# A change to a kernel

A Trainium2 kernel in Tile. Each change is traced through the code before it is run; then its result is given, and at the end why.

## The inputs

From the reference program:

~~~python
D_MODEL = 1024
BATCH = 1
SEQ = 2048
DEPTH = 1
N_MEM = 256
MIX_WIDTH = D_MODEL
CONV_WIDTH = MIX_WIDTH // 2
CONV_GROUPS = 8
CONV_K = 3
GLA_HEADS = 4
GLA_DV = (MIX_WIDTH - CONV_WIDTH) // GLA_HEADS
GLA_DK = GLA_DV // 2
GLA_K_TOTAL = GLA_HEADS * GLA_DK
GLA_V_TOTAL = GLA_HEADS * GLA_DV
GLA_LOWRANK = 16
GLA_GATE_NORM = 16.0
GLA_CHUNK = 64
XA_HEADS = 4
XA_HEAD_DIM = D_MODEL // XA_HEADS
D_FF = 4 * D_MODEL
EPS = 1e-6
SPLITS = [CONV_WIDTH, CONV_WIDTH, CONV_WIDTH,
          GLA_K_TOTAL, GLA_K_TOTAL, GLA_V_TOTAL, GLA_V_TOTAL,
          GLA_LOWRANK, GLA_LOWRANK]
W_IN_COLS = int(sum(SPLITS))
kernel_name = "hybrid_conv_gla_memxattn_encoder_block"
_drawn_inputs = setup_inputs
def setup_inputs(seed: int = 0) -> dict:
    key = jax.random.key(seed)
    ks = jax.random.split(key, 24)
    L, D = DEPTH, D_MODEL
    nrm = lambda k, shape, fan_in: jax.random.normal(k, shape, jnp.float32) * (fan_in ** -0.5)
    gain = lambda k, shape: 1.0 + 0.01 * jax.random.normal(k, shape, jnp.float32)
    bias = lambda k, shape: 0.1 * jax.random.normal(k, shape, jnp.float32)
    return {
        "x": jax.random.normal(ks[0], (BATCH, SEQ, D), jnp.float32),
        "mem": jax.random.normal(ks[1], (BATCH, N_MEM, D), jnp.float32),
        "mix_norm": gain(ks[2], (L, D)),
        "w_in": nrm(ks[3], (L, D, W_IN_COLS), D),
        "conv_w": nrm(ks[4], (L, CONV_K, CONV_WIDTH), CONV_K),
        "conv_norm": gain(ks[5], (L, CONV_WIDTH)),
        "w_af": nrm(ks[6], (L, GLA_LOWRANK, GLA_K_TOTAL), GLA_LOWRANK),
        "b_af": bias(ks[7], (L, GLA_K_TOTAL)),
        "w_ab": nrm(ks[8], (L, GLA_LOWRANK, GLA_K_TOTAL), GLA_LOWRANK),
        "b_ab": bias(ks[9], (L, GLA_K_TOTAL)),
        "gla_norm": gain(ks[10], (L, GLA_DV)),
        "w_out": nrm(ks[11], (L, MIX_WIDTH, D), MIX_WIDTH),
        "xa_norm": gain(ks[12], (L, D)),
        "mem_norm": gain(ks[13], (L, D)),
        "w_xq": nrm(ks[14], (L, D, D), D),
        "w_xkv": nrm(ks[15], (L, D, 2 * D), D),
        "w_xo": nrm(ks[16], (L, D, D), D),
        "mlp_norm": gain(ks[17], (L, D)),
        "w_up": nrm(ks[18], (L, D, D_FF), D),
        "w_down": nrm(ks[19], (L, D_FF, D), D_FF),
        "final_norm": gain(ks[20], (D,)),
    }
def setup_inputs(seed=0):
    import zlib
    import numpy as np
    out = dict(_drawn_inputs(seed))
    spreads = {}
    factors = {'mix_norm': 4.293,
     'conv_norm': 8.0,
     'b_af': 5.133,
     'b_ab': 4.993,
     'gla_norm': 8.0,
     'xa_norm': 8.0,
     'mem_norm': 8.0,
     'mlp_norm': 7.247,
     'final_norm': 5.925}
    for name, (base, spread) in spreads.items():
        noise = np.random.default_rng([zlib.crc32(name.encode()), seed]).standard_normal(out[name].shape)
        drawn = base * np.exp(spread * noise) if base else spread * noise
        out[name] = __import__('jax').numpy.asarray(drawn.astype(out[name].dtype))
    for name, factor in factors.items():
        out[name] = (out[name] * factor).astype(out[name].dtype)
    return out
~~~

## The kernel

This version passes the check below.

~~~python
from contextlib import ExitStack
import numpy as np
import concourse.bass as bass
import concourse.tile as tile
from concourse import mybir
from concourse._compat import with_exitstack
F32 = mybir.dt.float32
F32R = mybir.dt.float32r
I32 = mybir.dt.int32
AF = mybir.ActivationFunctionType
ALU = mybir.AluOpType
AX = mybir.AxisListType
EngineType = mybir.EngineType
P = 128
S = 2048
D = 1024
KT = D // P
TB = 512
EPS = 1e-6
NMEM = 256
XH = 4
H = 4
FF = 4096
@with_exitstack
def block_kernel(ctx, tc, x, mem, wm, wv, wlg, wlog, wout, wxk, wxv, wxqT, wxo, wup, wdn,
                 vecs, ones, consts, out):
    nc = tc.nc
    cpool = ctx.enter_context(tc.tile_pool(name="cpool", bufs=1))
    big = ctx.enter_context(tc.tile_pool(name="big", bufs=1))
    psp = ctx.enter_context(tc.tile_pool(name="psp", bufs=8, space=bass.MemoryType.PSUM))
    dram = ctx.enter_context(tc.tile_pool(name="dram", bufs=1, space=bass.MemoryType.DRAM))
    NA, NG = 25, 8
    def A4(dt=F32, shape=(P, 1024)):
        return big.tile(list(shape), dt, tag="a", name="a4", bufs=NA)
    def G4(dt=F32, shape=(P, 1024)):
        return big.tile(list(shape), dt, tag="g", name="g4", bufs=NG)
    def ST(dt=F32, shape=(P, 2048)):
        return big.tile(list(shape), dt, tag="st", name="st", bufs=2)
    def RAW(shape=(P, 1024)):
        return big.tile(list(shape), F32, tag="raw", name="raw", bufs=3)
    def CV():
        return big.tile([P, 1028], F32, tag="cv", name="cv", bufs=3)
    def T2(dt=F32, shape=(P, 512)):
        return big.tile(list(shape), dt, tag="t2", name="t2", bufs=7)
    def GT(dt=F32, shape=(P, 512)):
        return big.tile(list(shape), dt, tag="gt", name="gt", bufs=8)
    def SM(n, dt=F32):
        return big.tile([P, 16], dt, tag="sm", name="sm", bufs=11)[:, :n]
    def GS(n, dt=F32):
        return big.tile([P, 16], dt, tag="gs", name="gs", bufs=9)[:, :n]
    def PS(shape=(P, 512)):
        return psp.tile(list(shape), F32, tag="ps", name="ps", bufs=4)
    def PG(shape=(P, 512)):
        return psp.tile(list(shape), F32, tag="pg", name="pg", bufs=4)
    cst = cpool.tile([P, 514], F32, name="cst")
    ident = cst[:, 0:128]
    maskf = cst[:, 128:256].bitcast(I32).unsqueeze(1).broadcast_to([P, 4, P])
    reset = cst[:, 256:512]
    sgn = cst[:, 512:513]
    nsgn = cst[:, 513:514]
    vec = cpool.tile([P, 59], F32, name="vec")
    nc.sync.dma_start(vec, vecs)
    g_mix, g_xa, g_mem, g_mlp = (vec[:, 8 * i:8 * i + 8] for i in range(4))
    g_conv, g_gla, cw, one16 = vec[:, 32:36], vec[:, 36:37], vec[:, 37:49], vec[:, 49:50]
    g_fin, onec = vec[:, 50:58], vec[:, 58:59]
    oneb = cpool.tile([P, 128], F32R, name="oneb")
    one = T2()[:, :P]
    nc.sync.dma_start(one, ones)
    nc.vector.tensor_copy(oneb, one)
    nhalf = cpool.tile([P, 16], F32, name="nhalf")
    nc.vector.memset(nhalf, -0.5)
    zq = [dram.tile([P, S], F32, name=f"zq{i}") for i in range(2)]
    zk = [dram.tile([P, S], F32, name=f"zk{i}") for i in range(2)]
    zv = dram.tile([S, 512], F32, name="zv")
    zg = dram.tile([S, 512], F32, name="zg")
    zy = [dram.tile([P, S], F32, name=f"zy{i}") for i in range(8)]
    zA = dram.tile([D, 1024], F32, name="zA")
    zO = dram.tile([1024, D], F32, name="zO")
    x1d = dram.tile([D, S], F32, name="x1d")
    x2d = dram.tile([D, S], F32, name="x2d")
    def in_order(first, then):
        tc.add_manual_dep(then.ins, first.ins.name,
                          mybir.DependencyInfo(mybir.DependencyClass.NoSync, mybir.DependencyReason.DATA),
                          reason="one table set at a time")
    def split(src, hi, lo):
        mark["act"] = nc.scalar.copy(hi, src)
        nc.vector.tensor_tensor(out=lo, in0=src, in1=hi.bitcast(F32), op=ALU.subtract)
    mark = {}
    def behind(*keys):
        st = ExitStack()
        for k in keys:
            st.enter_context(tc.issue_after(mark[k].ins))
        return st
    def load_w(ap, shape=(P, 1024), T=A4):
        r = RAW(shape)
        mark["dma"] = nc.sync.dma_start(r, ap)
        hi, lo = T(F32R, shape), T(F32R, shape)
        split(r, hi, lo)
        return hi, lo
    def load_st(ap, shape=(P, D)):
        r = RAW(shape)
        nc.sync.dma_start(r, ap)
        w = ST(F32R, (P, 2) + tuple(shape[1:]))
        split(r, w[:, 0], w[:, 1])
        return w[:, 0], w[:, 1]
    def mm3(ps, L, R, first, last):
        (lh, ll), (rh, rl) = L, R
        nc.tensor.matmul(ps, lh, rh, start=first, stop=False)
        nc.tensor.matmul(ps, lh, rl, start=False, stop=False)
        mark["pe"] = nc.tensor.matmul(ps, ll, rh, start=False, stop=last)
    def rstd_of(ss, n, cnt, SM=SM, eng=nc.gpsimd):
        v = SM(n)
        eng.tensor_scalar(out=v, in0=ss, scalar1=1.0 / cnt, scalar2=EPS, op0=ALU.mult, op1=ALU.add)
        r = SM(n)
        nc.gpsimd.tensor_tensor(out=r, in0=v, in1=nhalf[:, :n], op=ALU.pow)
        return r
    def rstd_col(sq, PT):
        m = sq.shape[-1] // P
        ps = PT()
        for i in range(m):
            nc.tensor.matmul(ps[:, i:i + 1], sq[:, i * P:(i + 1) * P], onec, start=True, stop=True)
        return rstd_of(ps[:, :m], m, D, eng=nc.vector)
    def to_rows(rc, PT):
        m = rc.shape[-1]
        r = PT()[:, :m * P]
        for i in range(m):
            nc.tensor.matmul(r[:, i * P:(i + 1) * P], rc[:, i:i + 1].broadcast_to([P, P]), ident,
                             start=True, stop=True)
        return r
    def load_T(src, b, kp, xs):
        for j in range(2):
            kt = 2 * kp + j
            nc.sync.dma_start(xs[:, j], src[kt * P:(kt + 1) * P, b * TB:(b + 1) * TB])
        return xs
    def fold(tiles, SQ, eng):
        acc = None
        for t in tiles:
            sq = SQ()
            nc.scalar.activation(sq, t, AF.Square)
            if acc is None:
                acc = sq
            else:
                eng.tensor_tensor(out=acc, in0=acc, in1=sq, op=ALU.add)
        eng.tensor_tensor(out=acc[:, 0], in0=acc[:, 0], in1=acc[:, 1], op=ALU.add)
        return acc[:, 0]
    A2 = lambda dt=F32: A4(dt, (P, 2, TB))
    def blk_op(blk, kt, c0=0, n=TB):
        hi, lo = blk[kt // 2]
        return hi[:, kt % 2, c0:c0 + n], lo[:, kt % 2, c0:c0 + n]
    def prep_load(src, b, XS):
        return [load_T(src, b, kp, XS(kp)) for kp in range(4)]
    def prep_step(res, gain, r, kp, xt):
        hi, lo = A2(F32R), A2(F32R)
        for j in range(2):
            kt = 2 * kp + j
            nc.vector.scalar_tensor_tensor(out=xt[:, j], in0=xt[:, j], scalar=gain[:, kt:kt + 1], in1=r,
                                           op0=ALU.mult, op1=ALU.mult)
        split(xt, hi, lo)
        res.append((hi, lo))
    save = cpool.tile([P, 4, 8], F32, name="save")
    lr = []
    carry = cpool.tile([64, 8], F32, name="carry")
    def mtiles(tiles, blks, ws=None):
        ws = ws or [load_w(wm[idx]) for idx, _ in tiles]
        for bi, blk in enumerate(blks):
            for w, (_, evac) in zip(ws, tiles):
                ps = PS()
                for kt in range(KT):
                    sl = slice(kt * P, (kt + 1) * P)
                    mm3(ps, (w[0][:, sl], w[1][:, sl]), blk_op(blk, kt), kt == 0, kt == KT - 1)
                evac(bi, ps)
    def qk(hf, blks, ws):
        t0 = hf * 1024
        for pr in range(2):
            for z, idx, sc in ((zk, 2 + pr, 1.0), (zq, pr, 0.125)):
                def ev(bi, ps, z=z, sc=sc):
                    t = T2()
                    nc.scalar.mul(t, ps, sc)
                    nc.sync.dma_start(z[pr][:, t0 + bi * TB:t0 + (bi + 1) * TB], t)
                mtiles([(idx, ev)], blks, ws)
                ws = None
    def token_major(w, blks, t, n):
        ps = PS()[:, :n]
        for kt in range(KT):
            j, k = kt // w[0], kt % w[0]
            mm3(ps, blk_op(blks[t // 4], kt, (t % 4) * P, P), (w[1][j][0][:, k], w[1][j][1][:, k]),
                kt == 0, kt == KT - 1)
        return ps
    def vg_store(hf, t, ps, z, c, func):
        st = T2()[:, :256]
        if func is AF.Copy:
            nc.vector.tensor_copy(st, ps)
        else:
            nc.scalar.activation(st, ps, func)
        tok = hf * 1024 + t * P
        nc.sync.dma_start(z[tok:tok + P, c * 256:(c + 1) * 256], st)
    def vg(hf, blks, cs, meanwhile=None):
        def load(i):
            z, c = cs[i]
            f = load_st if i % 2 else load_w
            return 4, [f(wv[0 if z is zv else 1, c, j], (P, 4, 256)) for j in range(2)]
        w, nxt = None, load(0)
        for i, (z, c) in enumerate(cs):
            w, nxt = nxt, load(i + 1) if i + 1 < len(cs) else None
            for t in range(8):
                ps = token_major(w, blks, t, 256)
                vg_store(hf, t, ps, z, c, AF.Copy if z is zv else AF.Silu)
                if meanwhile:
                    next(meanwhile, None)
    def lr_g(hf, blks):
        lr.append((A4(F32R, (64, 1024)), A4(F32R, (64, 1024))))
        first = [w[32:64, 0:1] for w in lr[hf]]
        if hf == 0:
            for w in first:
                nc.vector.memset(w.bitcast(F32), 0.0)
        else:
            nc.scalar.copy(first[0], carry[32:64, 0:1])
            nc.vector.tensor_tensor(out=first[1], in0=carry[32:64, 0:1], in1=first[0].bitcast(F32), op=ALU.subtract)
        w = 3, [load_w(wlg[:, 3 * j:min(3 * j + 3, KT)], (P, min(3, KT - 3 * j), 288), T=G4) for j in range(3)]
        for b in range(2):
            lt = T2(F32, (P, 4, 64))
            nc.vector.memset(lt, 0.0)
            for t in range(4):
                ps = token_major(w, blks, 4 * b + t, 288)
                vg_store(hf, 4 * b + t, ps[:, 32:288], zg, 0, AF.Silu)
                nc.vector.tensor_copy(lt[:, t].rearrange("p (a b) -> p a b", a=2)[:, :, 0:16],
                                      ps[:, 0:32].rearrange("p (a b) -> p a b", a=2))
            ps = PG()
            for t in range(4):
                nc.tensor.transpose(ps[:64, t * P:(t + 1) * P], lt[:, t], ident)
            c0 = b * TB
            n = TB if b == 0 else TB - 1
            for r0, c1, n in ((0, c0, TB), (32, c0 + 1, n)):
                h_, l_ = (a[r0:r0 + 32, c1:c1 + n] for a in lr[hf])
                nc.scalar.activation(h_, ps[r0:r0 + 32, :n], AF.Identity, bias=one16[r0:r0 + 32])
                nc.vector.scalar_tensor_tensor(out=l_, in0=ps[r0:r0 + 32, :n], scalar=one16[r0:r0 + 32],
                                               in1=h_.bitcast(F32), op0=ALU.add, op1=ALU.subtract)
            if hf == 0 and b == 1:
                nc.vector.tensor_copy(carry[32:64, 0:1], ps[32:64, TB - 1:TB])
    def conv(hf, blks, cs, ws=None, meanwhile=None):
        n0 = 1022 if hf == 0 else 1026
        off = 1 if hf == 0 else 3
        a0 = 0 if hf == 0 else 1022
        def group(c, ws):
            HP, T = CV(), CV()
            if hf == 0:
                nc.vector.memset(HP[:, 0:1], 0.0)
            else:
                nc.vector.tensor_copy(HP[:, 0:3], save[:, c, 0:3])
                nc.vector.memset(HP[:, 1027:1028], 0.0)
            def ev_c(bi, ps):
                nc.scalar.copy(HP[:, off + bi * TB:off + (bi + 1) * TB], ps)
            def ev_u(bi, ps):
                sl = HP[:, off + bi * TB:off + (bi + 1) * TB]
                nc.vector.tensor_tensor(out=sl, in0=ps, in1=sl, op=ALU.mult)
                if bi == 1:
                    taps()
            def taps():
                nc.vector.tensor_scalar_mul(T[:, :n0], HP[:, 0:n0], cw[:, 3 * c:3 * c + 1])
                for tap in (1, 2):
                    nc.vector.scalar_tensor_tensor(out=T[:, :n0], in0=HP[:, tap:tap + n0],
                                                   scalar=cw[:, 3 * c + tap:3 * c + tap + 1],
                                                   in1=T[:, :n0], op0=ALU.mult, op1=ALU.add)
                if hf == 0:
                    nc.vector.tensor_copy(save[:, c, 0:3], HP[:, 1022:1025])
                else:
                    nc.vector.tensor_tensor(out=T[:, 0:2], in0=T[:, 0:2], in1=save[:, c, 4:6], op=ALU.mult)
            held = []
            def ev_b(bi, ps):
                if hf == 0 and c == 3 and bi == 0:
                    held.append(ps)
                    return
                for bj, pb in enumerate(held + [ps], start=bi - len(held)):
                    if hf == 0:
                        n = TB if bj == 0 else TB - 2
                        sl = T[:, bj * TB:bj * TB + n]
                        if bj == 1:
                            nc.vector.tensor_copy(save[:, c, 4:6], pb[:, TB - 2:TB])
                    else:
                        n = TB
                        sl = T[:, 2 + bj * TB:2 + (bj + 1) * TB]
                    nc.vector.tensor_tensor(out=sl, in0=pb[:, :n], in1=sl, op=ALU.mult)
            tiles = [(4 + 3 * c, ev_c), (5 + 3 * c, ev_u), (6 + 3 * c, ev_b)]
            if hf == 0 and c == 3:
                mtiles(tiles, blks)
            else:
                for t in tiles:
                    mtiles([t], blks, ws)
                    ws = None
                    if meanwhile and c == cs[-1]:
                        next(meanwhile, None)
            return T
        for c in cs:
            T = group(c, ws if c == cs[0] else None)
            nc.sync.dma_start(zy[c][:, a0:a0 + n0], T[:, :n0])
    def gla_decay(h, res):
        pr, r0 = h // 2, (h % 2) * 64
        hs = slice(h * P, (h + 1) * P)
        Q, K = [G4(), G4()], [G4(), G4()]
        pm, pe, de = GS(16), GS(16), GS(16)
        res.append((Q, K, de))
        for hf in range(2):
            for bi in range(2):
                ps = PG()
                sl = slice(bi * TB, (bi + 1) * TB)
                mm3(ps, (wlh[:, hs], wll[:, hs]), (lr[hf][0][:, sl], lr[hf][1][:, sl]), True, True)
                nc.scalar.activation(K[hf][:, sl], ps, AF.Abs)
                nc.vector.tensor_scalar_min(Q[hf][:, sl], ps, 0.0)
                yield
        exps = [nc.scalar.activation(K[hf], K[hf], AF.Exp, scale=-1.0) for hf in range(2)]
        yield
        lns = [nc.scalar.activation(K[hf], K[hf], AF.Ln, bias=1.0) for hf in range(2)]
        in_order(exps[1], lns[0])
        yield
        def sums(hf):
            nc.vector.tensor_tensor(out=K[hf], in0=Q[hf], in1=K[hf], op=ALU.subtract)
            for i in range(4):
                sl = slice(i * 256, (i + 1) * 256)
                nc.vector.tensor_tensor_scan(out=Q[hf][:, sl], data0=reset, data1=K[hf][:, sl], initial=0.0,
                                             op0=ALU.mult, op1=ALU.add)
            pv = Q[hf].rearrange("p (c t) -> p c t", t=P)
            m8 = pm[:, 8 * hf:8 * hf + 8].unsqueeze(2)
            nc.vector.tensor_copy(m8, pv[:, :, 63:64])
            nc.vector.tensor_copy(pe[:, 8 * hf:8 * hf + 8].unsqueeze(2), pv[:, :, 127:128])
            nc.vector.tensor_tensor(out=pv[:, :, 0:64], in0=pv[:, :, 0:64], in1=m8.broadcast_to([P, 8, 64]),
                                    op=ALU.subtract)
        def apply(hf):
            e = nc.scalar.activation(K[hf], Q[hf], AF.Exp, scale=nsgn)
            if hf == 0:
                in_order(lns[1], e)
            nc.scalar.activation(Q[hf], Q[hf], AF.Exp, scale=sgn)
            for T, z in ((K[hf], zk), (Q[hf], zq)):
                for bi in range(2):
                    r = GT()
                    c0 = hf * 1024 + bi * TB
                    for o in (0, 64):
                        nc.sync.dma_start(r[o:o + 64], z[pr][r0:r0 + 64, c0:c0 + TB])
                    sl = slice(bi * TB, (bi + 1) * TB)
                    nc.gpsimd.tensor_tensor(out=T[:, sl], in0=T[:, sl], in1=r, op=ALU.mult)
        sums(0)
        yield
        apply(0)
        sums(1)
        yield
        apply(1)
        yield
        nc.vector.memset(de, 0.0)
        nc.vector.tensor_tensor(out=de[0:64, 1:16], in0=pe[0:64, 0:15], in1=pm[0:64, 1:16], op=ALU.add)
        nc.vector.tensor_tensor(out=de[64:128, 0:15], in0=pe[64:128, 0:15], in1=pm[64:128, 1:16], op=ALU.add)
        nc.scalar.activation(de, de, AF.Exp, scale=1.0 / 16.0)
        yield
    def load_v(h, j):
        v = GT(F32, (P, 4, P))
        nc.sync.dma_start(v, zv[j * TB:(j + 1) * TB, h * P:(h + 1) * P].rearrange("(c p) d -> p c d", p=P))
        return v
    def chunk(c):
        return c // 8, slice((c % 8) * P, (c % 8 + 1) * P)
    def gla_states(h, Q, K, de):
        St = ST(F32, (P, 16, P))
        nc.vector.memset(St[0:64, 0], 0.0)
        nc.vector.memset(St[64:128, 15], 0.0)
        kts = [None] * 4
        def keys(j):
            pk = PG((P, 4, P))
            for c in range(4):
                hf, sl = chunk(4 * j + c)
                nc.tensor.transpose(pk[:, c], K[hf][:, sl], ident)
            kts[j] = GT(F32, (P, 4, P))
            nc.scalar.copy(kts[j], pk)
        def upd(j):
            v = load_v(h, j)
            pu = PG((P, 4, P))
            for c in range(4):
                nc.tensor.matmul(pu[:, c], kts[j][:, c], v[:, c], start=True, stop=True)
            c0 = 4 * j
            for r, lo, hi, sh in ((slice(0, 64), c0, min(c0 + 4, 15), 1), (slice(64, 128), max(c0, 1), c0 + 4, -1)):
                eb = de[r, lo + sh:hi + sh].unsqueeze(2).broadcast_to([64, hi - lo, P])
                nc.vector.tensor_tensor(out=St[r, lo + sh:hi + sh], in0=pu[r, lo - c0:hi - c0], in1=eb, op=ALU.mult)
        def scan():
            for i in range(2, 16):
                for r, a, b in ((slice(0, 64), i, i - 1), (slice(64, 128), 15 - i, 16 - i)):
                    nc.vector.scalar_tensor_tensor(out=St[r, a], in0=St[r, b], scalar=de[r, a:a + 1], in1=St[r, a],
                                                   op0=ALU.mult, op1=ALU.add)
        return St, keys, upd, scan
    def gla_out(h, Q, K, St):
        ats, ys = [None] * 4, [None] * 4
        def attn(j):
            pf, pb = PG((P, 4, P)), PG((P, 4, P))
            for c in range(4):
                hf, sl = chunk(4 * j + c)
                nc.tensor.matmul(pf[:, c], K[hf][0:64, sl], Q[hf][0:64, sl], start=True, stop=True)
                nc.tensor.matmul(pb[:, c], K[hf][64:128, sl], Q[hf][64:128, sl], start=True, stop=True)
            at = ats[j] = GT(F32, (P, 4, P))
            nc.scalar.copy(at, pb)
            nc.vector.copy_predicated(at, maskf, pf)
        def outp(j):
            v = load_v(h, j)
            po = PG((P, 4, P))
            for c in range(4):
                hf, sl = chunk(4 * j + c)
                nc.tensor.matmul(po[:, c], Q[hf][:, sl], St[:, 4 * j + c], start=True, stop=False)
                nc.tensor.matmul(po[:, c], ats[j][:, c], v[:, c], start=False, stop=True)
            sg = GT(F32, (P, 4, P))
            nc.sync.dma_start(sg, zg[j * TB:(j + 1) * TB, h * P:(h + 1) * P].rearrange("(c p) d -> p c d", p=P))
            y = ys[j] = GT(F32, (P, 4, P))
            nc.scalar.activation(y, po, AF.Square)
            ss = GS(4)
            nc.vector.tensor_reduce(out=ss, in_=y, op=ALU.add, axis=AX.X)
            r = rstd_of(ss, 4, P, GS)
            nc.vector.tensor_tensor(out=y, in0=po, in1=r.unsqueeze(2).broadcast_to([P, 4, P]), op=ALU.mult)
            nc.gpsimd.tensor_tensor(out=y, in0=y, in1=sg, op=ALU.mult)
        def fin(j):
            pt = PG((P, 4, P))
            for c in range(4):
                nc.tensor.transpose(pt[:, c], ys[j][:, c], ident)
            yt = GT(F32, (P, 4, P))
            nc.scalar.mul(yt, pt, g_gla)
            nc.sync.dma_start(zy[4 + h][:, j * TB:(j + 1) * TB], yt.rearrange("p c t -> p (c t)"))
        return attn, outp, fin
    rmem = cpool.tile([P, NMEM], F32, name="rmem")
    memT = []
    def mem_part(q):
        mt = G4(F32, (P, 4, NMEM))
        nc.sync.dma_start(mt, mem[q * TB:(q + 1) * TB, :].rearrange("(k p) t -> p k t", p=P))
        for j in range(2):
            hi, lo = GT(F32R, (P, 2, NMEM)), GT(F32R, (P, 2, NMEM))
            for i in range(2):
                kt = 4 * q + 2 * j + i
                if q == 0:
                    nc.scalar.activation(hi[:, i], mt[:, 2 * j + i], AF.Copy, scale=g_mem[:, kt:kt + 1])
                else:
                    nc.vector.tensor_scalar_mul(hi[:, i], mt[:, 2 * j + i], g_mem[:, kt:kt + 1])
                nc.vector.scalar_tensor_tensor(out=lo[:, i], in0=mt[:, 2 * j + i], scalar=g_mem[:, kt:kt + 1],
                                               in1=hi[:, i].bitcast(F32), op0=ALU.mult, op1=ALU.subtract)
            memT.append((hi, lo))
        return mt
    def kv_mm(wsrc, h, T, ws=None):
        ps = PS((P, 2, NMEM))
        for j in range(2):
            w = load_w(wsrc[2 * h + j], T=T) if ws is None else ws[j]
            for kt in range(KT):
                sl = slice(kt * P, (kt + 1) * P)
                mh, ml = memT[kt // 2]
                mm3(ps[:, j], (w[0][:, sl], w[1][:, sl]), (mh[:, kt % 2], ml[:, kt % 2]),
                    kt == 0, kt == KT - 1)
        return ps
    def kv_out(ps):
        hi, lo, v = T2(F32R, (P, 2, NMEM)), T2(F32R, (P, 2, NMEM)), T2(F32, (P, 2, NMEM))
        nc.vector.tensor_tensor(out=v, in0=ps, in1=rmem.unsqueeze(1).broadcast_to([P, 2, NMEM]), op=ALU.mult)
        split(v, hi, lo)
        return hi, lo
    def xa_key(h, K, T):
        kh, kl = K
        w = [load_w(wxqT[2 * h + j], T=T) for j in range(2)]
        for dt in range(KT):
            sl = slice(dt * P, (dt + 1) * P)
            ps = PS()
            for j in range(2):
                mm3(ps[:, :NMEM], (w[j][0][:, sl], w[j][1][:, sl]), (kh[:, j], kl[:, j]), j == 0, j == 1)
            st = T2()
            nc.scalar.activation(st[:, :NMEM], ps[:, :NMEM], AF.Copy, scale=g_xa[:, dt:dt + 1])
            nc.sync.dma_start(zA[sl, h * NMEM:(h + 1) * NMEM], st[:, :NMEM])
    def xa_value(h, V, T):
        vh, vl = V
        w = [load_w(wxo[2 * h + j], T=T) for j in range(2)]
        for m in range(2):
            for n in range(2):
                ns = slice(n * TB, (n + 1) * TB)
                ps = PS()
                for j in range(2):
                    mm3(ps, (vh[:, j, m * P:(m + 1) * P], vl[:, j, m * P:(m + 1) * P]),
                        (w[j][0][:, ns], w[j][1][:, ns]), j == 0, j == 1)
                st = T2()
                nc.scalar.copy(st, ps)
                row = h * NMEM + m * P
                nc.sync.dma_start(zO[row:row + P, ns], st)
    def y_tiles(b, kp):
        if b == 2 and kp < 2:
            w = ST(F32R, (P, 2, 2, TB))
            return [(w[:, 0, j], w[:, 1, j]) for j in range(2)]
        if b == 2:
            return [(GT(F32R), GT(F32R)) for j in range(2)]
        T = A4 if b == 1 else G4
        hi, lo = T(F32R, (P, 2, TB)), T(F32R, (P, 2, TB))
        return [(hi[:, j], lo[:, j]) for j in range(2)]
    def rsqrt(vs, rs):
        lns = [nc.scalar.activation(r, v, AF.Ln) for v, r in zip(vs, rs)]
        for j, (v, r) in enumerate(zip(vs, rs)):
            e = nc.scalar.activation(r, r, AF.Exp, scale=-0.5)
            if j == 0:
                in_order(lns[-1], e)
        for v, r in zip(vs, rs):
            t = T2()[:, :r.shape[-1]]
            nc.scalar.activation(t, r, AF.Square)
            nc.vector.tensor_tensor(out=t, in0=t, in1=v, op=ALU.mult)
            nc.vector.tensor_scalar(out=t, in0=t, scalar1=-0.5, scalar2=1.5, op0=ALU.mult, op1=ALU.add)
            nc.vector.tensor_tensor(out=r, in0=t, in1=r, op=ALU.mult)
    def y_load(b, kp):
        y = RAW((P, 2, TB))
        for j in range(2):
            nc.sync.dma_start(y[:, j], zy[2 * kp + j][:, b * TB:(b + 1) * TB])
        sqs = []
        if kp < 2:
            for j in range(2):
                sq, sh, sl = T2(), T2(F32R), T2(F32R)
                nc.scalar.activation(sq, y[:, j], AF.Square)
                split(sq, sh, sl)
                sqs.append((sq, sh, sl))
        return y, sqs
    def y_split(b, kp, y, sqs):
        PT = PS if b == 0 else PG
        vs = []
        for sq, sh, sl in sqs:
            ps = PT()
            nc.tensor.matmul(ps, oneb, sh, start=True, stop=False)
            nc.tensor.matmul(ps, oneb, sl, start=False, stop=True)
            nc.vector.tensor_scalar(out=ps, in0=ps, scalar1=1.0 / 64, scalar2=EPS, op0=ALU.mult, op1=ALU.add)
            vs.append(ps)
        rs = [sq for sq, _, _ in sqs]
        if rs:
            rsqrt(vs, rs)
        for j, r in enumerate(rs):
            c = 2 * kp + j
            nc.vector.scalar_tensor_tensor(out=y[:, j], in0=y[:, j], scalar=g_conv[:, c:c + 1], in1=r,
                                           op0=ALU.mult, op1=ALU.mult)
        res = y_tiles(b, kp)
        for j in range(2):
            split(y[:, j], *res[j])
        return res
    SB = 256
    NS = S // SB
    live = {}
    def xa_in(s, h=None):
        xs = []
        h = [(G4(F32R, (P, 4, SB)), G4(F32R, (P, 4, SB))) for q in range(2)] if h is None else h
        for q in range(2):
            xt = RAW((P, 4, SB)) if q == 0 else CV()[:, :D].rearrange("p (k t) -> p k t", k=4)
            nc.sync.dma_start(xt, x1d[q * TB:(q + 1) * TB, s * SB:(s + 1) * SB].rearrange("(k p) t -> p k t", p=P))
            n = len(h) // 2
            for i in range(n):
                split(xt[:, i * 4 // n:(i + 1) * 4 // n], *h[q * n + i])
            xs.append(xt)
        f = T2(F32, (P, 2, SB))
        sq = A4(F32, (P, 4, SB))
        nc.scalar.activation(sq, xs[0], AF.Square)
        nc.vector.tensor_tensor(out=f, in0=sq[:, 0:2], in1=sq[:, 2:4], op=ALU.add)
        nc.scalar.activation(sq, xs[1], AF.Square)
        nc.vector.tensor_tensor(out=sq[:, 0:2], in0=sq[:, 0:2], in1=sq[:, 2:4], op=ALU.add)
        nc.vector.tensor_tensor(out=f, in0=f, in1=sq[:, 0:2], op=ALU.add)
        nc.vector.tensor_tensor(out=f[:, 0], in0=f[:, 0], in1=f[:, 1], op=ALU.add)
        n = 8 // len(h)
        live[s] = dict(xs=xs, f=f[:, 0], pr=[],
                       h=[(h[kt // n][0][:, kt % n], h[kt // n][1][:, kt % n]) for kt in range(KT)])
    def xa_rstd(s):
        L = live[s]
        r = rstd_col(L["f"], PG)
        L["sc"], L["nsc"] = SM(2), SM(2)
        nc.vector.tensor_scalar_mul(L["sc"], r, 1.0 / 16)
        nc.vector.tensor_scalar_mul(L["nsc"], r, -1.0 / 16)
    def xa_scores(s, i, n):
        L = live[s]
        ns = slice(n * TB, (n + 1) * TB)
        ts_ = slice(i * P, (i + 1) * P)
        ps = PS((P, 2, NMEM))
        pv = ps.rearrange("p a b -> p (a b)")
        for kt in range(KT):
            hh, hl = L["h"][kt]
            mm3(pv, (hh[:, ts_], hl[:, ts_]), (wA[kt][0][:, ns], wA[kt][1][:, ns]), kt == 0, kt == KT - 1)
        mx, sm, rs = SM(2), SM(2), SM(2)
        nc.vector.tensor_reduce(out=mx, in_=ps, op=ALU.max, axis=AX.X)
        nc.vector.tensor_scalar_mul(mx, mx, L["nsc"][:, i:i + 1])
        pr = T2(F32, (P, 2, NMEM))
        for j in range(2):
            nc.scalar.activation(pr[:, j], ps[:, j], AF.Exp, bias=mx[:, j:j + 1], scale=L["sc"][:, i:i + 1],
                                 accum_out=sm[:, j:j + 1])
        nc.vector.reciprocal(rs, sm)
        nc.vector.tensor_tensor(out=pr, in0=pr, in1=rs.unsqueeze(2).broadcast_to([P, 2, NMEM]), op=ALU.mult)
        L["pr"].append(pr.rearrange("p a b -> p (a b)"))
    def xa_probs(s, i):
        L = live[s]
        if i == 0:
            L["p"] = [(GT(F32R, (P, 2, SB)), GT(F32R, (P, 2, SB))) for _ in range(4)]
        ts_ = slice(i * P, (i + 1) * P)
        for n in range(2):
            src = L["pr"][2 * i + n]
            ps = PG((P, 4, P))
            for j in range(4):
                nc.tensor.transpose(ps[:, j], src[:, j * P:(j + 1) * P], ident)
            for a in range(2):
                hi, lo = (w[:, :, ts_] for w in L["p"][2 * n + a])
                split(ps[:, 2 * a:2 * a + 2], hi, lo)
    def xa_out(s, q):
        L = live[s]
        xt = L["xs"][q]
        for i in range(4):
            ds = slice((4 * q + i) * P, (4 * q + i + 1) * P)
            ps = PG()[:, :SB]
            for kt in range(KT):
                ph, pl = L["p"][kt // 2]
                mm3(ps, (wO[kt][0][:, ds], wO[kt][1][:, ds]), (ph[:, kt % 2], pl[:, kt % 2]), kt == 0, kt == KT - 1)
            nc.vector.tensor_tensor(out=xt[:, i], in0=ps, in1=xt[:, i], op=ALU.add)
        nc.sync.dma_start(x2d[q * TB:(q + 1) * TB, s * SB:(s + 1) * SB].rearrange("(k p) t -> p k t", p=P), xt)
    def xa_last(s):
        L = live[s]
        pss = [(PG if d % 2 == 0 else PS)()[:, :SB] for d in range(KT)]
        for kt in range(KT):
            ph, pl = L["p"][kt // 2]
            for d in range(KT):
                ds = slice(d * P, (d + 1) * P)
                mm3(pss[d], (wO[kt][0][:, ds], wO[kt][1][:, ds]), (ph[:, kt % 2], pl[:, kt % 2]),
                    kt == 0, kt == KT - 1)
        for q in range(2):
            xt = L["xs"][q]
            for i in range(4):
                nc.vector.tensor_tensor(out=xt[:, i], in0=pss[4 * q + i], in1=xt[:, i], op=ALU.add)
            nc.sync.dma_start(x2d[q * TB:(q + 1) * TB, s * SB:(s + 1) * SB].rearrange("(k p) t -> p k t", p=P), xt)
    XR = lambda i: RAW((P, 2, TB)) if i % 2 == 0 else CV()[:, :D].rearrange("p (j t) -> p j t", j=2)
    def block_sq(b, eng):
        xs = prep_load(x, b, lambda i: A2())
        return xs, fold(xs, A2, eng)
    def block_rows(rc, PT):
        r = T2()
        nc.scalar.copy(r, to_rows(rc, PT))
        return r
    def block_steps(xs, r):
        blk = []
        for kp in range(4):
            prep_step(blk, g_mix, r, kp, xs[kp])
        return blk
    with tc.manual_schedule(engines={EngineType.PE}):
        mts = [mem_part(0)]
        ws = [load_w(wxk[0])]
        mts.append(mem_part(1))
        ws.append(load_w(wxk[1]))
        nc.sync.dma_start(cst, consts)
        mps = kv_mm(wxk, 0, G4, ws)
        sq = fold([mt[:, 2 * j:2 * j + 2] for mt in mts for j in range(2)], lambda: T2(F32, (P, 2, NMEM)), nc.vector)
        nc.scalar.copy(rmem, to_rows(rstd_col(sq, PS), PS))
        K0 = kv_out(mps)
        K1 = kv_mm(wxk, 1, A4)
        xa_key(0, K0, G4)
        with behind("dma", "act"):
            xs0, sq0 = block_sq(0, nc.vector)
        K1 = kv_out(K1)
        K2 = kv_mm(wxk, 2, A4)
        ws = [load_w(wxk[6 + j], T=A4) for j in range(2)]
        rc0 = rstd_col(sq0, PG)
        xa_key(1, K1, G4)
        with behind("dma", "act"):
            xs1, sq1 = block_sq(1, nc.gpsimd)
        r0 = block_rows(rc0, PG)
        K2 = kv_out(K2)
        K3 = kv_mm(wxk, 3, A4, ws)
        xa_key(2, K2, G4)
        blks = [block_steps(xs0, r0)]
        rc1 = rstd_col(sq1, PG)
        K3 = kv_out(K3)
        r1 = block_rows(rc1, PG)
        xa_key(3, K3, G4)
        w0 = [load_w(wm[2])]
        blks.append(block_steps(xs1, r1))
    qk(0, blks, w0)
    lr_g(0, blks)
    vg(0, blks, ((zg, 1), (zv, 0), (zv, 1)))
    conv(0, blks, range(4))
    with tc.manual_schedule(engines={EngineType.PE}):
        V0 = kv_mm(wxv, 0, G4)
        V1 = kv_mm(wxv, 1, G4)
        V0 = kv_out(V0)
        xa_value(0, V0, G4)
        with behind("dma", "act"):
            xs0, sq0 = block_sq(2, nc.vector)
        V1 = kv_out(V1)
        V2 = kv_mm(wxv, 2, G4)
        rc0 = rstd_col(sq0, PG)
        xa_value(1, V1, G4)
        with behind("dma", "act"):
            xs1, sq1 = block_sq(3, nc.gpsimd)
        r0 = block_rows(rc0, PG)
        V2 = kv_out(V2)
        V3 = kv_mm(wxv, 3, G4)
        xa_value(2, V2, G4)
        blks = [block_steps(xs0, r0)]
        rc1 = rstd_col(sq1, PG)
        V3 = kv_out(V3)
        r1 = block_rows(rc1, PG)
        xa_value(3, V3, G4)
        w0 = [load_w(wm[2])]
        blks.append(block_steps(xs1, r1))
    qk(1, blks, w0)
    lr_g(1, blks)
    wl = T2(F32, (64, 512))
    nc.sync.dma_start(wl, wlog)
    wls = A4(F32R, (64, 2, 512))
    wlh, wll = wls[:, 0], wls[:, 1]
    split(wl, wlh, wll)
    dec = []
    def decays():
        gens = [gla_decay(h, dec) for h in (0, 1)]
        for g in gens:
            for _ in range(4):
                next(g)
                yield
        for g in gens:
            for _ in g:
                yield
    with tc.manual_schedule(engines={EngineType.PE, EngineType.Activation, EngineType.DVE}):
        meanwhile = decays()
        vg(1, blks, ((zg, 1), (zv, 0), (zv, 1)), meanwhile)
        for _ in meanwhile:
            pass
    St, keys, upd, scan = gla_states(0, *dec[0])
    w0 = [load_st(wm[4])]
    with behind("pe"):
        for j in range(5):
            if j < 4:
                keys(j)
            if j > 0:
                upd(j - 1)
    scan()
    for h in range(H):
        attn, outp, fin = gla_out(h, *dec[h][:2], St)
        if h + 1 < H:
            St, keys, upd, scan = gla_states(h + 1, *dec[h + 1])
        for j in range(6):
            if j < 4:
                attn(j)
                if h + 1 < H:
                    keys(j)
            if 0 < j < 5:
                outp(j - 1)
                if h + 1 < H:
                    upd(j - 1)
            if j > 1:
                fin(j - 2)
        if h + 1 < H:
            scan()
        if h + 2 < H:
            for _ in gla_decay(h + 2, dec):
                pass
    nxt, wo = [], []
    def first_y():
        for kp in (0, 1):
            wo.append(load_w(wout[kp]))
            nxt.append(y_split(0, kp, *y_load(0, kp)))
            yield
    conv(1, blks, range(4), w0, first_y())
    nxt += [y_split(0, kp, *y_load(0, kp)) for kp in (2, 3)]
    wo += [load_w(wout[kt]) for kt in range(2, KT)]
    for b in range(4):
        bs = slice(b * TB, (b + 1) * TB)
        yb, nxt = nxt, []
        if b == 3:
            xts, pss = [], []
            xa_in(0, [(A4(F32R, (P, 4, SB)), A4(F32R, (P, 4, SB))) for q in range(2)])
            for d in range(KT):
                xts.append(GT())
                nc.sync.dma_start(xts[d], x[d * P:(d + 1) * P, bs])
                pss.append((PS if d % 2 == 0 else PG)())
            for kt in range(KT):
                for d in range(KT):
                    ds = slice(d * P, (d + 1) * P)
                    mm3(pss[d], (wo[kt][0][:, ds], wo[kt][1][:, ds]), yb[kt // 2][kt % 2], kt == 0, kt == KT - 1)
            for d in range(KT):
                nc.vector.tensor_tensor(out=xts[d], in0=pss[d], in1=xts[d], op=ALU.add)
                nc.sync.dma_start(x1d[d * P:(d + 1) * P, bs], xts[d])
            continue
        for dp in range(KT // 2):
            ld = y_load(b + 1, dp)
            xt = load_T(x, b, dp, CV()[:, :D].rearrange("p (j t) -> p j t", j=2))
            for j in range(2):
                d = 2 * dp + j
                ds = slice(d * P, (d + 1) * P)
                ps = PS()
                for kt in range(KT):
                    mm3(ps, (wo[kt][0][:, ds], wo[kt][1][:, ds]), yb[kt // 2][kt % 2], kt == 0, kt == KT - 1)
                nc.vector.tensor_tensor(out=xt[:, j], in0=ps, in1=xt[:, j], op=ALU.add)
                nc.sync.dma_start(x1d[ds, bs], xt[:, j])
            nxt.append(y_split(b + 1, dp, *ld))
    row = lambda z, kt: z[kt * P:(kt + 1) * P, :]
    wA = [load_w(row(zA, kt)) if kt < 6 else load_st(row(zA, kt)) for kt in range(KT)]
    xa_rstd(0)
    for i in range(4):
        xa_scores(0, i // 2, i % 2)
        if i == 0:
            xa_in(1, [(GT(F32R, (P, 2, SB)), GT(F32R, (P, 2, SB))) for _ in range(4)])
            xa_rstd(1)
            wO = [load_w(row(zO, kt), T=A4 if kt < 6 else G4) for kt in range(KT)]
    for s in range(NS):
        if s + 1 < NS:
            xa_scores(s + 1, 0, 0)
            if s > 0:
                xa_probs(s, 0)
            xa_scores(s + 1, 0, 1)
            if s > 0:
                xa_probs(s, 1)
            xa_scores(s + 1, 1, 0)
            xa_scores(s + 1, 1, 1)
            if s == 0:
                xa_probs(s, 0)
                xa_probs(s, 1)
        else:
            xa_probs(s, 0)
            xa_probs(s, 1)
            for kp in range(4):
                prep_step(blks[0], g_mlp, rs[0], kp, load_T(x2d, 0, kp, XR(kp)))
            ws = [load_w(wup[f]) for f in range(2)]
            xa_last(s)
            for kp in range(4):
                prep_step(blks[1], g_mlp, rs[1], kp, load_T(x2d, 1, kp, XR(kp)))
            continue
        xa_out(s, 0)
        if s + 2 < NS:
            xa_in(s + 2)
        else:
            G2 = lambda: G4(F32, (P, 2, TB))
            rs, blks = [A4()[:, :TB], A4()[:, :TB]], [[], []]
            sq = [fold(prep_load(x2d, b, XR), G2, nc.gpsimd) for b in (0, 1)]
        xa_out(s, 1)
        if s + 2 < NS:
            xa_rstd(s + 2)
        else:
            for b in range(2):
                nc.scalar.copy(rs[b], to_rows(rstd_col(sq[b], PS), PS))
    def final_norm(acc, cs, n, hf, sq):
        PT = PG if hf == 0 else PS
        r = to_rows(rstd_col(sq, PT), PT)
        for d in range(KT):
            nc.vector.scalar_tensor_tensor(out=acc[d][:, cs], in0=acc[d][:, cs], scalar=g_fin[:, d:d + 1], in1=r,
                                           op0=ALU.mult, op1=ALU.mult)
            c0 = hf * 1024 + cs.start
            nc.sync.dma_start(out[d * P:(d + 1) * P, c0:c0 + n], acc[d][:, cs])
    G = 2
    NG_ = FF // P // G
    for hf in range(2):
        hs = slice(hf * 1024, (hf + 1) * 1024)
        acc = []
        for d in range(KT):
            if d < 4:
                if d % 2 == 0:
                    two = ST(F32, (P, 2, 1024))
                acc.append(two[:, d % 2])
            else:
                acc.append(G4())
            nc.sync.dma_start(acc[d], x2d[d * P:(d + 1) * P, hs])
        early = []
        for g in range(NG_):
            fs = range(G * g, G * g + G)
            if g > 0:
                ws = [load_w(wup[f]) for f in fs]
            if hf == 0 and g in (NG_ - 4, NG_ - 3):
                b = 2 + g - (NG_ - 4)
                r = CV()[:, :TB]
                early.append((r, fold([load_T(x2d, b, kp, RAW((P, 2, TB))) for kp in range(4)], A2, nc.gpsimd)))
            us = [[None] * G for _ in range(2)]
            last = g == NG_ - 1
            for bi in range(2):
                for j in range(G):
                    ps = PS()
                    for kt in range(KT):
                        ks = slice(kt * P, (kt + 1) * P)
                        mm3(ps, (ws[j][0][:, ks], ws[j][1][:, ks]), blk_op(blks[bi], kt), kt == 0, kt == KT - 1)
                    r = T2()
                    nc.scalar.activation(r, ps, AF.Relu)
                    u = T2()
                    nc.vector.scalar_tensor_tensor(out=u, in0=ps, scalar=0.0, in1=r, op0=ALU.max, op1=ALU.mult)
                    if j == 0:
                        ut = G4(F32R, (P, 2, TB))
                        uh, ul = ut[:, 0], ut[:, 1]
                    else:
                        uh, ul = GT(F32R), GT(F32R)
                    split(u, uh, ul)
                    us[bi][j] = (uh, ul)
                if last and hf == 0 and bi == 0:
                    nb = [[], []]
                    for kp in range(4):
                        prep_step(nb[0], g_mlp, early[0][0], kp, load_T(x2d, 2, kp, RAW((P, 2, TB))))
            wd = [load_w(wdn[f]) for f in fs]
            if last and hf == 0:
                ws = [load_w(wup[f]) for f in range(G)]
            if hf == 0 and g in (NG_ - 3, NG_ - 2):
                r, sq = early[g - (NG_ - 3)]
                nc.scalar.copy(r, to_rows(rstd_col(sq, PS), PS))
            cols = [(0, TB), (TB, TB)]
            if last and hf == 1:
                cols = [(0, TB), (TB, SB), (TB + SB, SB)]
            late = []
            for c0, n in cols:
                cs = slice(c0, c0 + n)
                sq = None
                for d in range(KT):
                    ds = slice(d * P, (d + 1) * P)
                    ps = PG()[:, :n]
                    for j in range(G):
                        uh, ul = us[c0 // TB][j]
                        o = c0 % TB
                        mm3(ps, (wd[j][0][:, ds], wd[j][1][:, ds]), (uh[:, o:o + n], ul[:, o:o + n]),
                            j == 0, j == G - 1)
                    nc.vector.tensor_tensor(out=acc[d][:, cs], in0=ps, in1=acc[d][:, cs], op=ALU.add)
                    if last and hf == 0 and (c0 // TB * 8 + d) % 4 == 3:
                        kp = (c0 // TB * 8 + d) // 4
                        prep_step(nb[1], g_mlp, early[1][0], kp, load_T(x2d, 3, kp, RAW((P, 2, TB))))
                    if last:
                        q = GT()[:, :n]
                        nc.scalar.activation(q, acc[d][:, cs], AF.Square)
                        if sq is None:
                            sq = q
                        else:
                            nc.gpsimd.tensor_tensor(out=sq, in0=sq, in1=q, op=ALU.add)
                for f in late:
                    f()
                if last:
                    late = [lambda a=(acc, cs, n, hf, sq): final_norm(*a)]
            for f in late:
                f()
            if last and hf == 0:
                blks = nb
def kernel(x, mem, mix_norm, w_in, conv_w, conv_norm, w_af, b_af, w_ab, b_ab, gla_norm, w_out,
           xa_norm, mem_norm, w_xq, w_xkv, w_xo, mlp_norm, w_up, w_down, final_norm):
    import concourse.bacc as bacc
    from concourse.bass_utils import run_bass_kernel_spmd
    f = np.float32
    def mtiles(w):
        n = w.shape[1] // P
        return np.ascontiguousarray(np.asarray(w).reshape(KT, P, n, P).transpose(2, 1, 0, 3)).reshape(n, P, D)
    w_in = np.asarray(w_in)[0]
    cb, cc, cu = w_in[:, 0:512], w_in[:, 512:1024], w_in[:, 1024:1536]
    cols = [w_in[:, 1536:2048]]
    for c in range(4):
        sl = slice(c * P, (c + 1) * P)
        cols += [cc[:, sl], cu[:, sl], cb[:, sl]]
    wm = mtiles(np.concatenate(cols, axis=1))
    wv = w_in[:, 2048:3072].reshape(2, 4, P, 4, 256).transpose(3, 0, 2, 1, 4).reshape(2, 2, 2, P, 4, 256)
    wlg = np.concatenate([w_in[:, 3072:3104], w_in[:, 2560:2816]], axis=1).reshape(KT, P, 288).transpose(1, 0, 2)
    wlog = np.zeros((64, H, 2, 64), f)
    wlog[0:16, :, 0] = np.asarray(w_af)[0].reshape(16, H, 64)
    wlog[32:48, :, 1] = np.asarray(w_ab)[0].reshape(16, H, 64)
    wlog[16, :, 0] = np.asarray(b_af)[0].reshape(H, 64)
    wlog[16, :, 1] = np.asarray(b_ab)[0].reshape(H, 64)
    w_xkv = np.asarray(w_xkv)[0]
    vec = lambda a: np.asarray(a).reshape(-1, P).T
    vecs = np.concatenate([vec(mix_norm), vec(xa_norm), vec(mem_norm), vec(mlp_norm), vec(conv_norm),
                           vec(gla_norm), np.asarray(conv_w)[0].reshape(3, 4, P).transpose(2, 1, 0).reshape(P, 12),
                           (np.arange(P) == 16).astype(f)[:, None], vec(final_norm), np.ones((P, 1), f)], axis=1)
    i = np.arange(P)
    ones = ((i[:, None] // 64) == (i[None, :] // 64)).astype(f)
    consts = np.zeros((P, 514), f)
    consts[:, 0:128] = np.eye(P)
    consts[:, 128:256] = i[:, None] <= i[None, :]
    consts[:, 256:512] = (np.arange(256) % 64) != 0
    consts[:64, 512], consts[64:, 512] = 1 / 16, -1 / 16
    consts[:64, 513], consts[64:, 513] = -1 / 16, 1 / 16
    given = {
        "x": np.asarray(x)[0].T, "mem": np.asarray(mem)[0].T, "wm": wm, "wv": wv, "wlg": wlg,
        "wlog": wlog.reshape(64, 512), "wout": np.asarray(w_out)[0].reshape(KT, P, D),
        "wxk": mtiles(w_xkv[:, :D]), "wxv": mtiles(w_xkv[:, D:]),
        "wxqT": np.asarray(w_xq)[0].T.reshape(KT, P, D), "wxo": np.asarray(w_xo)[0].reshape(KT, P, D),
        "wup": mtiles(np.asarray(w_up)[0]), "wdn": np.asarray(w_down)[0].reshape(FF // P, P, D),
        "vecs": vecs, "ones": ones, "consts": consts,
    }
    nc = bacc.Bacc("TRN2", target_bir_lowering=False, num_devices=1)
    arrays, args = {}, []
    for name, a in given.items():
        a = np.ascontiguousarray(a)
        arrays[f"in_{name}"] = a
        args.append(nc.dram_tensor(f"in_{name}", a.shape, mybir.dt.from_np(a.dtype), kind="ExternalInput").ap())
    res = nc.dram_tensor("out_y", (D, S), F32, kind="ExternalOutput").ap()
    with tile.TileContext(nc) as tc:
        block_kernel(tc, *args, res)
    r = run_bass_kernel_spmd(nc, [arrays], core_ids=[0])
    return np.ascontiguousarray(r.results[0]["out_y"].reshape(D, S).T)[None]
~~~

## The check

Each version is built for the chip and then run in the instruction-level simulator with its race detector on. The run must end, and the outputs must be finite and agree with the reference within bounds. A version can fail by a data race, a semaphore race, a deadlock, NaN or inf, wrong values, a read of memory that it has not written, or a refusal by the build. The simulator fills memory that was never written with NaN and refuses most reads of bytes that still belong to an earlier tile. Tile gives a tile its slot at its first write; tiles of one tag take their slots in the order in which the code first writes them, while other ready work may be reordered; a deadlock over slots is found when the kernel is built.

## Change 1, to the kernel above

~~~diff
--- before.py
+++ after.py
@@ -194,14 +194,14 @@
             nc.scalar.activation(st, ps, func)
         tok = hf * 1024 + t * P
         nc.sync.dma_start(z[tok:tok + P, c * 256:(c + 1) * 256], st)
-    def vg(hf, blks, cs, meanwhile=None):
-        def load(i):
-            z, c = cs[i]
-            f = load_st if i % 2 else load_w
-            return 4, [f(wv[0 if z is zv else 1, c, j], (P, 4, 256)) for j in range(2)]
-        w, nxt = None, load(0)
-        for i, (z, c) in enumerate(cs):
-            w, nxt = nxt, load(i + 1) if i + 1 < len(cs) else None
+    VG = ((zg, 1), (zv, 0), (zv, 1))
+    def vg_load(i):
+        z, c = VG[i]
+        f = load_st if i % 2 else load_w
+        return 4, [f(wv[0 if z is zv else 1, c, j], (P, 4, 256)) for j in range(2)]
+    def vg(hf, blks, nxt, meanwhile=None):
+        for i, (z, c) in enumerate(VG):
+            w, nxt = nxt, vg_load(i + 1) if i + 1 < len(VG) else None
             for t in range(8):
                 ps = token_major(w, blks, t, 256)
                 vg_store(hf, t, ps, z, c, AF.Copy if z is zv else AF.Silu)
@@ -217,6 +217,7 @@
             nc.scalar.copy(first[0], carry[32:64, 0:1])
             nc.vector.tensor_tensor(out=first[1], in0=carry[32:64, 0:1], in1=first[0].bitcast(F32), op=ALU.subtract)
         w = 3, [load_w(wlg[:, 3 * j:min(3 * j + 3, KT)], (P, min(3, KT - 3 * j), 288), T=G4) for j in range(3)]
+        nxt = vg_load(0)
         for b in range(2):
             lt = T2(F32, (P, 4, 64))
             nc.vector.memset(lt, 0.0)
@@ -237,6 +238,7 @@
                                                in1=h_.bitcast(F32), op0=ALU.add, op1=ALU.subtract)
             if hf == 0 and b == 1:
                 nc.vector.tensor_copy(carry[32:64, 0:1], ps[32:64, TB - 1:TB])
+        return nxt
     def conv(hf, blks, cs, ws=None, meanwhile=None):
         n0 = 1022 if hf == 0 else 1026
         off = 1 if hf == 0 else 3
@@ -407,8 +409,9 @@
             ss = GS(4)
             nc.vector.tensor_reduce(out=ss, in_=y, op=ALU.add, axis=AX.X)
             r = rstd_of(ss, 4, P, GS)
-            nc.vector.tensor_tensor(out=y, in0=po, in1=r.unsqueeze(2).broadcast_to([P, 4, P]), op=ALU.mult)
-            nc.gpsimd.tensor_tensor(out=y, in0=y, in1=sg, op=ALU.mult)
+            for c in range(4):
+                nc.vector.scalar_tensor_tensor(out=y[:, c], in0=po[:, c], scalar=r[:, c:c + 1], in1=sg[:, c],
+                                               op0=ALU.mult, op1=ALU.mult)
         def fin(j):
             pt = PG((P, 4, P))
             for c in range(4):
@@ -660,8 +663,7 @@
         w0 = [load_w(wm[2])]
         blks.append(block_steps(xs1, r1))
     qk(0, blks, w0)
-    lr_g(0, blks)
-    vg(0, blks, ((zg, 1), (zv, 0), (zv, 1)))
+    vg(0, blks, lr_g(0, blks))
     conv(0, blks, range(4))
     with tc.manual_schedule(engines={EngineType.PE}):
         V0 = kv_mm(wxv, 0, G4)
@@ -688,7 +690,7 @@
         w0 = [load_w(wm[2])]
         blks.append(block_steps(xs1, r1))
     qk(1, blks, w0)
-    lr_g(1, blks)
+    w1 = lr_g(1, blks)
     wl = T2(F32, (64, 512))
     nc.sync.dma_start(wl, wlog)
     wls = A4(F32R, (64, 2, 512))
@@ -706,7 +708,7 @@
                 yield
     with tc.manual_schedule(engines={EngineType.PE, EngineType.Activation, EngineType.DVE}):
         meanwhile = decays()
-        vg(1, blks, ((zg, 1), (zv, 0), (zv, 1)), meanwhile)
+        vg(1, blks, w1, meanwhile)
         for _ in meanwhile:
             pass
     St, keys, upd, scan = gla_states(0, *dec[0])
@@ -744,9 +746,10 @@
             wo.append(load_w(wout[kp]))
             nxt.append(y_split(0, kp, *y_load(0, kp)))
             yield
+        wo.append(load_w(wout[2]))
     conv(1, blks, range(4), w0, first_y())
     nxt += [y_split(0, kp, *y_load(0, kp)) for kp in (2, 3)]
-    wo += [load_w(wout[kt]) for kt in range(2, KT)]
+    wo += [load_w(wout[kt]) for kt in range(3, KT)]
     for b in range(4):
         bs = slice(b * TB, (b + 1) * TB)
         yb, nxt = nxt, []
~~~

### Trace

1. Hunks in order.
 - `vg`'s inner `load` becomes `VG` and `vg_load(i)`. `vg` takes `nxt` as a parameter. Tags touched: "a", "raw", "st".
 - `lr_g` calls `vg_load(0)` after the `wlg` loads and returns it (four "a" tiles, two "raw").
 - `outp`: one DVE `tensor_tensor` plus one GpSimd `tensor_tensor` become four DVE `scalar_tensor_tensor` on `po`, `r`, `sg`, `y`.
 - The half 0 call becomes `vg(0, blks, lr_g(0, blks))`.
 - Half 1 holds `w1` across the `wl` and `wls` lines, then passes it to `vg`.
 - `first_y` appends `load_w(wout[2])` after its loop, and the later list starts at 3.

2. Names and the weight rotation. `VG = ((zg, 1), (zv, 0), (zv, 1))` stands after `zv` and `zg` are created, and holds the tuple both old calls passed. In `w, nxt = nxt, vg_load(i + 1) if i + 1 < len(VG) else None` the conditional binds only the second element.
 - Trip i=0: w = load 0 (zg columns 256:512, source `wv[1, 1, j]`), nxt = load 1.
 - Trip i=1: w = load 1 (`wv[0, 0, j]`, through `load_st`), nxt = load 2.
 - Trip i=2: w = load 2 (`wv[0, 1, j]`), nxt = None.
 Each pair is `(4, [two tiles])`, so `token_major` reads `w[1][kt // 4][.][:, kt % 4]`, kt 0 to 7, inside (P, 4, 256). The pairing of weight and target is the old one.

3. Evaluation order in half 0. Python evaluates the argument `lr_g(0, blks)` before entering `vg`, so `lr_g` still traces first. Does its local `nxt` disturb the outer list used by `first_y`? No: in `lr_g` it is assigned locally, and in `vg` it is a parameter. The local `w` in `lr_g` is already the `3, [...]` tuple when `vg_load(0)` runs, and `vg_load` does not assign it.

4. "a" slots, 25 of 4 KiB. In half 0, `blks` holds four pairs for each of two blocks. Each of those is an `A2` tile (P, 2, TB), so a block has 4 × 2 = 8 tiles and two blocks have 16, not 8. Add `lr[0]` 2, giving 18. Load 0 takes 4, giving 22. Load 2 would make 26, above 25.
 - Does load 2 then wait for something behind it? Its traced place is trip i=1, after the eight token groups of trip 0, the only readers of load 0. Load 0's four slots come back without load 2. At this stage, in traced order, the peak is 22.
 - During `lr_g`, earlier `qk` weights may still hold slots. Their readers are the `qk` matmuls, which precede in code and need nothing from load 0.

5. Half 1 has two more `lr` tiles: 16 + 4 = 20. Load 0 makes 24. `wls`, one tile of (64, 2, 512) at 4 KiB per partition, makes 25, exactly full. Load 2 needs four more.
 - In the old order `wls` came before load 0, so the same 25 were held. Only the order of first writes moved.
 - Could load 0 ahead of `wls` create a cycle? Load 0's slots need the last `qk` weights to retire. Those matmuls need `blks`, existing weights, PS banks and T2 staging, none of them `wls`. `wls` then needs one more slot: 20 + 4 leaves one once the `qk` weights are gone. No reader of load 0 is required first.
 - Inside the manual region, load 2's splits follow trip 0's token groups on ACT and DVE. Those groups need load 0, `blks`, PS banks, T2 slots, and interleaved decay steps that read `wlh`, `wll` and `lr`. All have slots. After trip 0, load 0's four slots return and load 2 fits: 21 + 4 = 25.

6. What sits between load 0 and its readers in `lr_g`? T2 tiles (`lt`, store staging), PS and PG banks, and reads of `wlg` weights. None takes an "a" slot, since `lr[hf]` gets its first writes (memset, or copy from `carry`) before load 0. In half 1 the two column-0 writes precede `vg_load(0)` too, so `lr[1]` keeps its place in the order of the tag.

7. "raw", 3 slots: three `wlg` raws, then two new ones. The fourth waits for the first split, whose outputs are "g" tiles. Six "g" tiles are wanted of eight, and the earlier holders are `xa_key` or `xa_value` weights, read by matmuls already traced. The fifth likewise. "st": load 1 takes both slots at the head of `vg`, as before. In half 0 nothing holds them; in half 1 half 0's readers are past. `w0 = [load_st(wm[4])]` follows with load 1 consumed.

8. `mark`. The new loads update `mark["dma"]` and `mark["act"]`. The next `behind("dma", "act")` comes after `kv_mm` loads have overwritten both. `behind("pe")` takes the last `mm3`, in `vg` trip 2, unaffected.

9. `outp` operands. `po[:, c]` is (P, 128) in PSUM, `r[:, c:c + 1]` is (P, 1) fp32 in SBUF, `sg[:, c]` and `y[:, c]` are in SBUF. The Trainium skill's PSUM page allows a VectorE instruction one PSUM tensor input and does not count pointer scalars. There is one here, and every start partition is 0. The value is po·r·sg, the old product in the same association.

10. Ordering around `y`. ACT writes the Square, `tensor_reduce` reads all of `y`, GpSimd makes `r`, then the four DVE writes overwrite `y`. The VectorE page warns that consecutive DVE ops do not protect a read after write. `r` crosses from GpSimd and the framework emits that wait, so the reduce has finished too. `po` is read by ACT, then by DVE behind the same chain, so the two do not meet in one bank. `fin` transposes `ys[j]`, now last written by DVE, a tracked dependency.

11. Could DVE waiting for `sg` deadlock over the eight "gt" slots? First writes remain v, sg, y. The new ops require `y`'s slot, which follows `sg`'s anyway. The DMA into `sg` depends on finished zg stores and a slot freed by earlier tiles. No later tile is required.

12. `first_y`. In `conv(1, ...)`, c == 3 takes the else branch: three tiles, three `next` calls. The first gives wo[0], the second wo[1], the third resumes after the second yield, appends `wout[2]` and ends, with the end absorbed by the `None` default. `range(3, KT)` adds five, total 8 in index order.
 - "a" then: 16 `blks`, two live conv weights, 4 earlier `wo` tiles, 2 new: 24 of 25. `lr` and `wls` ended with the decays. Later `wo` tiles wait on `blks`, whose last readers are the conv matmuls already traced.

13. Weighing. The riskiest access is load 0 ahead of `wls` at exactly 25 slots. It is closed by load 0's readers needing, of tag "a", only tiles already placed, and by load 2 being traced after them. The `outp` operands are legal and ordered through `r`. No fault stands; the forecast is a pass.

Verdict before the run: it passes the check (chance of passing: 88 in 100).

### Result

The version passed the check.

## Why change 1 passed

A near version deadlocked:

~~~text
DeadlockException: Deadlock detected!
Tile gt_8118 (needed by I-8119, InstDMACopy from kernel.py::762) is waiting for a slot of tag 'gt' (without tag= or offset=, a tile's tag is its name) of pool 'big' (bufs=8); all of that tag's slots are held by gt_7686, gt_7687, gt_7688, gt_7689, gt_7754, gt_7755, gt_7756, gt_7757.
Tile st_7520 (needed by I-7521, InstTensorCopy from kernel.py::86) is waiting for a slot of tag 'st' (without tag= or offset=, a tile's tag is its name) of pool 'big' (bufs=2); all of that tag's slots are held by st_6979, st_6984.
[cut]
~~~

From that version to this one:

~~~diff
--- before.py
+++ after.py
@@ -746,10 +746,9 @@
             wo.append(load_w(wout[kp]))
             nxt.append(y_split(0, kp, *y_load(0, kp)))
-            if kp == 1:
-                wo.extend(load_st(wout[kt]) for kt in (2, 3))
             yield
+        wo.append(load_w(wout[2]))
     conv(1, blks, range(4), w0, first_y())
     nxt += [y_split(0, kp, *y_load(0, kp)) for kp in (2, 3)]
-    wo += [load_w(wout[kt]) for kt in range(4, KT)]
+    wo += [load_w(wout[kt]) for kt in range(3, KT)]
     for b in range(4):
         bs = slice(b * TB, (b + 1) * TB)
~~~

The easiest place to break is where the early output weight lives. `wo.append(load_w(wout[2]))` uses tag "a", so `wo[2]` keeps the storage it had before and only its place in the order moves. At that point "a" holds 16 `blks` tiles, 2 conv weights, 4 earlier `wo` tiles and 2 new ones: 24 of 25. In the projection loop the eight `wo` pairs take 16, and `y_tiles` for b=1 takes 8 more, again 24.

The near version used `load_st` for `wout[2]` and `wout[3]`, filling both "st" slots until the b=3 matmuls. `y_tiles` for b == 2, kp < 2, also needs `ST`. That tile waits for weights whose last reader is b=3. b=2's matmuls also read those weights and need the missing `ST` tile, which closes the cycle. The b=3 writes to `GT()` wait behind it for b=2's tiles. The message fits: `st_7520` waits on `st_6979` and `st_6984`, likely the two weights. `gt_8118` waits on eight "gt" tiles, likely the b=2 tiles of kp 2 and 3 (4 each).

The deciding rule is that a slot returns only after the last access to its tile, here its last reader. The cycle was found at build, so the near version gives no program.

On a chip. No chip run of this version is shown, and a pass in the simulator leaves that open.

The trace in hindsight. The forecast was right. Step 12 decided the part the near version tests: three `next` calls, the append on the third, and 24 of 25 "a" slots. It stopped at the conv stage, though. It did not follow `wo[2]` to b=3 or add the eight `y_tiles` of b=1, and it never set the choice of `load_w` against the `ST` tiles of b=2. Steps 4 and 5 recount correctly at 22 and 25. The pass settles the doubts over load 0 ahead of `wls` and over the "gt" order in `outp`, for the build and simulator only.

To carry over. When a weight load is moved earlier in a kernel with shared slot tags, check which tag its helper uses. Then follow the tile to its last reader and look for any tile of that tag first written before that reader and needed by it or by an earlier reader.
